# A change to a kernel

A Trainium2 kernel in raw Bass. Each change is traced through the code before it is run; then its result is given, and at the end why.

## The inputs

From the reference program:

~~~python
D_MODEL = 1024
BATCH = 1
SEQ = 256
DEPTH = 2
GRID_W = 64
CTX_LEN = 256
HEAD_DIM = 64
ROPE_BASE = 10000.0
NORM_EPS = 1e-6
GN_EPS = 1e-5
NEG_INF = -1e30
NA_HEADS = D_MODEL // HEAD_DIM // 2
NA_ROWS = 8
NA_COLS = 16
RET_HEADS = D_MODEL // HEAD_DIM // 2
RET_CHUNK = 128
W_A = NA_HEADS * HEAD_DIM
W_B = RET_HEADS * HEAD_DIM
AB_SPLITS = (W_A, 2 * W_A, 3 * W_A, 3 * W_A + W_B, 3 * W_A + 2 * W_B, 3 * W_A + 3 * W_B)
AB_IN = 3 * W_A + 4 * W_B
AB_OUT = W_A + W_B
SWA_Q_HEADS = D_MODEL // HEAD_DIM
SWA_KV_HEADS = 4
SWA_WINDOW = 128
SWA_Q_W = SWA_Q_HEADS * HEAD_DIM
SWA_KV_W = SWA_KV_HEADS * HEAD_DIM
SWA_IN = SWA_Q_W + 2 * SWA_KV_W
SWA_OUT = SWA_Q_W
PEER_HEADS = 8
PEER_KEYS = 128
PEER_EXPERTS = PEER_KEYS * PEER_KEYS
PEER_TOPK = 16
PEER_QDIM = 256
PEER_BLOCK = 128
kernel_name = 'hybrid_na_retention_swa_peer'
_drawn_inputs = setup_inputs
def setup_inputs(seed: int = 0) -> dict:
    key = jax.random.key(seed)
    ks = jax.random.split(key, 24)
    f32 = jnp.float32
    n_even = (DEPTH + 1) // 2
    n_odd = DEPTH // 2
    nrm = lambda k, shape, s: jax.random.normal(k, shape, f32) * s
    base_decay = jnp.log(-jnp.log1p(-jnp.power(2.0, -5.0 - jnp.arange(RET_HEADS, dtype=f32))))
    return {
        'x': nrm(ks[0], (BATCH, SEQ, D_MODEL), 1.0),
        'c': nrm(ks[1], (BATCH, D_MODEL), 1.0),
        'ctx': nrm(ks[2], (BATCH, CTX_LEN, D_MODEL), 1.0),
        'c_ctx': nrm(ks[3], (D_MODEL,), 1.0),
        'mod_w': nrm(ks[4], (DEPTH, D_MODEL, 6 * D_MODEL), D_MODEL ** -0.5),
        'mod_b': nrm(ks[5], (DEPTH, 6 * D_MODEL), 0.02),
        'norm1_g': 1.0 + nrm(ks[6], (DEPTH, D_MODEL), 0.02),
        'norm2_g': 1.0 + nrm(ks[7], (DEPTH, D_MODEL), 0.02),
        'ab_w_in': nrm(ks[8], (n_even, D_MODEL, AB_IN), D_MODEL ** -0.5),
        'ab_w_out': nrm(ks[9], (n_even, AB_OUT, D_MODEL), AB_OUT ** -0.5),
        'na_q_norm': 1.0 + nrm(ks[10], (n_even, HEAD_DIM), 0.02),
        'na_k_norm': 1.0 + nrm(ks[11], (n_even, HEAD_DIM), 0.02),
        'na_rpb': nrm(ks[12], (n_even, NA_HEADS, 2 * NA_ROWS - 1, 2 * NA_COLS - 1), 0.1),
        'ret_log_decay': base_decay[None, None, :] + nrm(ks[13], (n_even, 2, RET_HEADS), 0.05),
        'swa_w_in': nrm(ks[14], (n_odd, D_MODEL, SWA_IN), D_MODEL ** -0.5),
        'swa_w_out': nrm(ks[15], (n_odd, SWA_OUT, D_MODEL), SWA_OUT ** -0.5),
        'swa_q_norm': 1.0 + nrm(ks[16], (n_odd, HEAD_DIM), 0.02),
        'swa_k_norm': 1.0 + nrm(ks[17], (n_odd, HEAD_DIM), 0.02),
        'swa_sink': nrm(ks[18], (n_odd, SWA_Q_HEADS), 0.5),
        'peer_w_q': nrm(ks[19], (DEPTH, D_MODEL, PEER_HEADS * PEER_QDIM), D_MODEL ** -0.5),
        'peer_sub_keys': nrm(ks[20], (DEPTH, PEER_HEADS, 2, PEER_KEYS, PEER_QDIM // 2), (PEER_QDIM // 2) ** -0.5),
        'peer_u': nrm(ks[21], (DEPTH, PEER_EXPERTS, D_MODEL), D_MODEL ** -0.5),
        'peer_v': nrm(ks[22], (DEPTH, PEER_EXPERTS, D_MODEL), 0.5),
    }
def setup_inputs(seed=0):
    import zlib
    import numpy as np
    out = dict(_drawn_inputs(seed))
    spreads = {}
    factors = {'na_q_norm': 5.492,
     'na_k_norm': 4.765,
     'na_rpb': 3.386,
     'swa_q_norm': 8.0,
     'swa_k_norm': 8.0,
     'swa_sink': 8.0}
    for name, (base, spread) in spreads.items():
        noise = np.random.default_rng([zlib.crc32(name.encode()), seed]).standard_normal(out[name].shape)
        drawn = base * np.exp(spread * noise) if base else spread * noise
        out[name] = __import__('jax').numpy.asarray(drawn.astype(out[name].dtype))
    for name, factor in factors.items():
        out[name] = (out[name] * factor).astype(out[name].dtype)
    return out
~~~

## The kernel

This version passes the check below. Parts that the changes do not touch are left out, as marked.

~~~python
from contextlib import ExitStack
import numpy as np
import concourse.bass as bass
from concourse import mybir
ALU = mybir.AluOpType
ACT = mybir.ActivationFunctionType
AX = mybir.AxisListType.X
F32 = mybir.dt.float32
U32 = mybir.dt.uint32
P = 128
D = 1024
KC = D // P
TOK = 256
NT = 2 * TOK // P
HD = 64
# ... lines 16 to 25 left out
TOPK = 16
NU = 7
# ... lines 28 to 78 left out
def backbone(nc, a, out):
    with ExitStack() as ctx:
        def sb(name, shape, dt=F32):
            return ctx.enter_context(nc.sbuf_tensor(name, shape, dt))
        def sem(name):
            return ctx.enter_context(nc.semaphore(name))
        PASS = [(0, [2, 3]), (0, [0, 1]), (1, [0]), (1, [1])]
        NORM = [(0, [2, 3]), (0, [0, 1]), (1, [2, 3]), (1, [0]), (1, [1])]
        KIND0 = ["q", "k", "v", "rq", "rk", "rv", "gate"]
        UNITS, U_OF = [], []
        for l, tl in NORM:
# ... lines 90 to 103 left out
        ITEMS, I_OF = [], []
        for l, heads_of, tl in ((0, HEADS0, [2, 3]), (0, HEADS0, [0, 1]), (1, HEADS1, [0]), (1, KV1, [0]), (1, HEADS1, [1])):
# ... lines 106 to 108 left out
        EARLY, LATE = 2, 3
# ... lines 110 to 114 left out
        T_OF = np.cumsum([0] + [len(tl) for _, tl in PASS]).tolist()
# ... lines 116 to 119 left out
        ROW = {k: n for n, k in enumerate([(p, w) for p in range(4) for w in ("g1", "A2", "sh2", "g2")
                                           if (p, w) != (3, "g2")])}
        VEC = {"g1": 2, "sh2": 3, "A2": 4, "g2": 5}
        X = sb("resid", [P, NT, D])
# ... lines 124 to 133 left out
        sums = sb("sums", [P, 3, 16])
        late = sb("late_sums", [P, 4, 16])
        gst = sb("gn_stats", [P, 4, 2, 8])
# ... lines 137 to 151 left out
        UB = sb("u_rows", [P, NU, D])
        VB = sb("v_rows", [P, NV, D])
        H2 = sb("h2", [P, 3, D])
        AR = sb("arena", [P, 18432])
# ... lines 156 to 161 stand in the diff
        KA = view(2048, 4096, "p (w c n) -> p w c n", w=2, c=4)
        VA = view(6144, 4096, "p (w t n) -> p w t n", w=2, t=NT)
        SK = view(0, 2048, "p (h n) -> p h n", h=16)
# ... lines 165 to 168 left out
        O = view(10240, 2048, "p (t n) -> p t n", t=2)
        XN = O
        HT = view(12288, 2048, "p (k n) -> p k n", k=KC)
        M0 = 14336
        SQ = view(M0, 1024, "p (b n) -> p b n", b=2)
# ... lines 174 to 176 left out
        PT = view(M0 + 1024, 1024, "p (b k n) -> p b k n", b=2, k=4)
        NB = view(M0 + 2048, 2048, "p (b t n) -> p b t n", b=2, t=2)
        ST = view(M0, 2048, "p (b w n) -> p b w n", b=2, w=2)
        DC = view(M0 + 2048, 1024, "p (w n) -> p w n", w=2)
        DT = view(M0 + 3072, 1024, "p (w n) -> p w n", w=2)
        DC0 = UB[:, 0:4, :].rearrange("p b (h n) -> p (b h) n", h=2)
        OC = view(M0, 1024, "p (t n) -> p t n", t=2)
        ROWS0 = {"g1": VB[:, 2, :], "A2": VB[:, 3, :], "sh2": VB[:, 4, :], "g2": G2[:, :]}
        G1 = [ROWS0["g1"], AR[:, M0:M0 + 1024], AR[:, 8192:9216], AR[:, M0:M0 + 1024]]
# ... lines 186 to 197 stand in the diff
            return EARLY_W[n % NE].rearrange("p (k n) -> p k n", k=2)
        def early_acc(i):
            return VB[:, i % 2, 512:1024]
        def early_cols(i0, i1):
            return PS[:, 5 if i0 < 6 else 7, 128 + 4 * i0:128 + 4 * i1]
        QTB = view(M0, 512, "p (b n) -> p b n", b=2)
# ... lines 204 to 209 stand in the diff
        ld_mask = sem("ld_mask")
        lg_e, lg_done = sem("lg_e"), sem("lg_done")
        w_in = [sem(f"w_in{i}") for i in range(NW)]
        mod_mm, mod_row, mod_tr, mc_done = sem("mod_mm"), sem("mod_row"), sem("mod_tr"), sem("mc_done")
        row_mm, row_ev = sem("row_mm"), sem("row_ev")
        n_ms, n_rt, n_rs = sem("n_ms"), sem("n_rt"), sem("n_rs")
        n1_xn, n1_tr, n1_ev = sem("n1_xn"), sem("n1_tr"), sem("n1_ev")
        pr_half, pr_mm, pr_free, pr_sq, pr_ms = sem("pr_half"), sem("pr_mm"), sem("pr_free"), sem("pr_sq"), sem("pr_ms")
        pr_rt, pr_qn, pr_tr, pr_ev, pr_gate, pr_key = sem("pr_rt"), sem("pr_qn"), sem("pr_tr"), sem("pr_ev"), sem("pr_gate"), sem("pr_key")
        at_s, at_max, at_exp, at_tr = sem("at_s"), sem("at_max"), sem("at_exp"), sem("at_tr")
        at_pT, at_pv, at_o = sem("at_pT"), sem("at_pv"), sem("at_o")
        at_d, at_a = sem("at_d"), sem("at_a")
        nb_in = [sem(f"nb_in{i}") for i in range(2)]
# ... lines 223 to 229 stand in the diff
        pq_mm, pq_ev, ps_mm, tp_done = sem("pq_mm"), sem("pq_ev"), sem("ps_mm"), sem("tp_done")
        routed, exps_done = sem("routed"), sem("exps_done")
        u_in = [sem(f"u_in{i}") for i in range(NU)]
        v_in = [sem(f"v_in{i}") for i in range(NV1 + NU)]
        u_dot, act_done, w_ready = sem("u_dot"), sem("gelu_done"), sem("w_ready")
        sw_zero, sw_ready, idx_t = sem("sw_zero"), sem("sw_ready"), sem("idx_turned")
        v_used, tile_added, half_added, st_out = sem("v_used"), sem("tile_added"), sem("half_added"), sem("st_out")
# ... lines 237 to 253 left out
        def out_groups(p):
            nt, o0 = len(PASS[p][1]), 2 * T_OF[p]
# ... lines 256 to 270 left out
        for j in (2, 3, 4):
            in_groups(j, U_OF[j])
        out_groups(2)
        in_groups(5, U_OF[5])
        out_groups(3)
# ... lines 276 to 282 stand in the diff
            return W[:, n % NW, :].rearrange("p (k n) -> p k n", k=4 if key[0] == "wq" else 2)
        def c_norm(j):
            return [2.0] + [0.5 * len(NORM[j][1])] * 4
        def c_proj(j):
            u0, u1 = U_OF[j]
# ... lines 288 to 293 left out
        def c_out(p):
            nt = len(PASS[p][1])
            return [1.8] + [0.5, 0.5, 3.3, 4.7] * nt + [3.3, 4.7] * nt
        def c_prep(p):
            nt = len(PASS[p][1])
# ... lines 299 to 305 left out
        S1 = TOPK * 8
        c1 = c_norm(1) + c_proj(1) + c_attn(1) + c_ret(1) + c_out(1) + c_prep(1)
        c2 = c_norm(3) + c_proj(3) + c_attn(EARLY) + [1.0] * 3
# ... lines 309 to 315 stand in the diff
                  4: table_of((c_prep(2)[READY[2]:], 4 * S1 + 1, 4 * S1 + 42), (c3[:-12], 4 * S1 + 42, 4 * S1 + 6 * TOPK + 8),
                              ([1.0] * 12, 5 * S1 - 12, 5 * S1 + 84))}
# ... lines 318 to 365 left out
        def _(sp):
# ... lines 367 to 397 left out
        def _(pool):
# ... lines 399 to 447 left out
        def _(pe):
# ... lines 449 to 466 left out
            def early_sums():
                pe.wait_ge(em_one, 1)
                for i in range(8):
                    pe.wait_ge(em_sum, 8 * (i + 1))
                    if i == 6:
                        pe.wait_ge(row_ev, ROW[0, "g2"] + 1)
# ... lines 473 to 477 left out
            def mod_turn(l, b):
                if l == 1 and b == 0:
                    pe.wait_ge(row_ev, ROW[1, "g2"] + 1)
# ... lines 481 to 485 left out
                mm.then_inc(mod_tr, 1)
# ... lines 487 to 494 stand in the diff
                    pe.wait_ge(row_ev, n - 1)
                for k in range(KC):
                    mm = nc.tensor.matmul(PS[:, bank + k // 4, (k % 4) * P:(k % 4 + 1) * P],
                                          MC[l][:, v * KC + k, c:c + 1].broadcast_to([P, P]), ident, start=True, stop=True)
                mm.then_inc(row_mm, 1)
            def norm1(j):
                yield
                tl = NORM[j][1]
                nt = len(tl)
# ... lines 504 to 511 stand in the diff
                        pe.wait_ge(n1_ev, u - 1)
                    for kk in range(2):
                        for e in range(nt):
                            mm = turn(PS[:, 2 + m % 2, (kk * nt + e) * P:(kk * nt + e + 1) * P],
# ... lines 516 to 518 left out
            def proj(j):
                u0, u1 = P_OF[j]
                pe.wait_ge(n1_ev, 4 * min(j, 4) + 4)
                if j:
                    done = (0, 1, 2, 2, 2, 3)[j]
                    pe.wait_ge(pq_ev, 16 * done)
                    pe.wait_ge(tp_done, 16 * done)
                    pe.wait_ge(row_ev, ROW[done - 1, "g2"] + 1)
                if j == 4:
                    pe.wait_ge(at_max, I_OF[EARLY][1])
                    pe.wait_ge(at_o, I_OF[EARLY][1])
                    pe.wait_ge(row_ev, ROW[2, "sh2"] + 1)
# ... lines 531 to 544 stand in the diff
                                    mm.then_inc((pr_half, pr_mm)[half], 1)
                            if part == 0:
                                mm.then_inc(pr_key, 1)
                        for half in range(2 if j != 4 else 0):
# ... lines 549 to 555 stand in the diff
                                yield
                    m = u - 2
# ... lines 558 to 568 left out
            def attn(n):
                i0, i1 = I_OF[n]
                j = J_OF[n]
                pe.wait_ge(pr_ev, turned[U_OF[j][1]])
# ... lines 573 to 575 left out
                for i in range(i0, i1 + 2):
                    if i < i1:
# ... lines 578 to 582 left out
                        else:
                            q, k = Q1T[lo:lo + HD, t, h // 2, :], K1T[lo:lo + HD, h // 4, :]
                            k = k[:, 0:3 * P] if n == EARLY else k
                        if i >= 2:
                            pe.wait_ge(at_max if ITEMS[i - 2][2] < 2 else at_exp, i - 1)
                        nk = {0: TOK, EARLY: 3 * P}.get(n, 2 * TOK)
                        nc.tensor.matmul(PS[:, i % 2, 0:nk], q, k, start=True, stop=True).then_inc(at_s, 1)
                    if i0 <= i - 1 < i1:
# ... lines 591 to 597 stand in the diff
                    if i - 2 >= i0:
                        m = i - 2
                        l, h, t = ITEMS[m]
                        kts = {0: [2, 3], 1: [0, 1, 2, 3], EARLY: KEYS1[0:3], 4: KEYS1}[n]
                        pe.wait_ge(at_pT, m + 1)
                        if m >= 2:
# ... lines 604 to 610 stand in the diff
            def out_turn(q):
                pe.wait_ge(at_o, LAST_I[2] - 2 + 2 * q)
# ... lines 613 to 615 left out
            def out_part(u, half):
                pe.wait_ge(op_ev, 2 * T_OF[2] + half + 1)
                for k in range(4):
                    if k % 2 == 0:
                        w = w_wait(pe, ("out", 2, u, half, k // 2))
                    mm = nc.tensor.matmul(PS[:, u, :], HT[:, 4 * half + k, 0:P], w[:, k % 2, :], start=half + k == 0, stop=half + k == 4)
                mm.then_inc((op_half, op_mm)[half], 1)
# ... lines 623 to 677 left out
            def gate_piece(k):
                u = P_OF[0][1] + k // 2
                half = k % 2
# ... lines 681 to 688 left out
            def ret0():
                pe.wait_ge(at_o, I_OF[0][1])
                pe.wait_ge(at_exp, I_OF[0][1])
                for k in range(HEADS0 // 2 + 1):
# ... lines 693 to 702 left out
                    for m in range(2 * k - 2, 2 * k) if k else ():
                        pe.wait_ge(rt_m, m + 1)
# ... lines 705 to 710 left out
                pe.wait_ge(pr_free, U_OF[0][1])
# ... lines 712 to 714 left out
            def ret(p):
                per = p + 1
                pe.wait_ge(at_o, I_OF[p][1])
                pe.wait_ge(at_exp, I_OF[p][1])
                for h in range(HEADS0 + 1):
                    if h < HEADS0:
# ... lines 721 to 731 stand in the diff
                    if h >= 1:
                        m = h - 1
                        pe.wait_ge(rt_m, RET[p] + per * h)
# ... lines 735 to 741 stand in the diff
                    yield
                yield
            def outp(p):
                l, tl = PASS[p]
                nt, t0 = len(tl), T_OF[p]
                pe.wait_ge(at_o, LAST_I[p])
# ... lines 748 to 752 left out
                for u, (b, e) in enumerate(OUT[p]):
                    t = tl[e]
                    if u < nt:
                        if l == 0:
                            pe.wait_ge(rt_o, 2 * p + u + 1)
                        for q in range(2):
# ... lines 759 to 764 stand in the diff
                            yield
                        pe.wait_ge(op_ev, 2 * (t0 + u + 1))
                    if u == 0 and p == 0:
                        pe.wait_ge(row_ev, ROW[0, "sh2"] + 1)
                    if u >= 2:
                        pe.wait_ge(op_x, 2 * t0 + u - 1)
                    for half in range(2):
                        for k in range(4):
                            if k % 2 == 0:
                                w = w_wait(pe, ("out", p, b, half, k // 2))
                            mm = nc.tensor.matmul(PS[:, u % 2, :], HT[:, 4 * half + k, (t % 2) * P:(t % 2 + 1) * P], w[:, k % 2, :],
                                                  start=half + k == 0, stop=half + k == 4)
# ... lines 777 to 801 stand in the diff
                    pe.wait_ge(pq_ev, 16 * p + m + 1)
                    if m >= 2:
                        pe.wait_ge(tp_done, 16 * p + m - 1)
                    apart = p == 0 and m in HELD
# ... lines 806 to 826 stand in the diff
                            pe.wait_ge(pq_ev, n - 1)
                        for k in range(KC):
                            if k % 4 == 0:
                                w = w_wait(pe, ("wq", p, hp // 4, hp % 4 // 2, k // 4))
# ... lines 831 to 842 stand in the diff
                        continue
                    if s % S1 == 1 and s > 1:
                        pe.wait_ge(tile_added, s // S1)
# ... lines 846 to 875 left out
        def _(act):
# ... lines 877 to 902 left out
            def proj(j):
# ... lines 904 to 906 left out
                if j == 5:
                    act.wait_ge(ps_mm, 48)
                for u in range(u0, u1 + 2):
# ... lines 910 to 914 left out
                    if u < u1 and UNITS[u][3] in NORMED:
                        n = normed[u]
                        wd = 256 if UNITS[u][3] == "kv" else 512
# ... lines 918 to 921 left out
                        if n >= 2:
# ... lines 923 to 929 stand in the diff
                        act.wait_ge(pr_ms, n + 1)
                        nc.scalar.activation(nst[:, n % 2, 1, :], nst[:, n % 2, 0, :], ACT.Sqrt).then_inc(pr_rt, 1)
                    m = u - 2
                    if m >= u0 and UNITS[m][3] in TURNED:
# ... lines 934 to 937 left out
                        if l == 0:
                            dst = (QA[:, int(kind == "rq"), :, e * P:(e + 1) * P] if kind in ("q", "rq")
                                   else KA[:, int(kind == "rk"), :, t * P:(t + 1) * P])
                        else:
                            dst = Q1T[:, t, 4 * g:4 * g + 4, :] if kind == "q" else K1T[:, :, (t + 2) % 4 * P:((t + 2) % 4 + 1) * P]
# ... lines 943 to 945 left out
            def attn(n):
# ... lines 947 to 957 left out
                for i in range(i0, i1 + 2):
                    if i < i1:
                        _, h, t = ITEMS[i]
# ... lines 961 to 1005 left out
            def row0(which):
                n = ROW[0, which]
                bank = (0, 6)[n % 2]
# ... lines 1009 to 1032 left out
            def outp(p):
                l, tl = PASS[p]
                nt, t0 = len(tl), T_OF[p]
                yield
                for u, (b, e) in enumerate(OUT[p]):
                    t = tl[e]
                    for n in range(2 * u, 2 * u + 2) if u < nt else ():
                        q = n % 2
                        act.wait_ge(op_tr, 2 * t0 + n + 1)
                        if n == 0 and p < 3:
                            act.dma_start(SK, a["subk"][l]).then_inc(sk_in, 16)
                        nc.scalar.activation(HT[:, 4 * q:4 * q + 4, (t % 2) * P:(t % 2 + 1) * P],
                                             PS[:, 2 + q, :].rearrange("p (c n) -> p c n", c=4), ACT.Copy).then_inc(op_ev, 1)
# ... lines 1046 to 1052 left out
            def prep(p):
                l, tl = PASS[p]
                nt, t0 = len(tl), T_OF[p]
                root("n2", t0 + nt - 1, tl[-1:])
# ... lines 1057 to 1072 stand in the diff
                            act.wait_ge(ps_mm, 16 * p + hp - 1)
                        nc.scalar.activation(QTB[:, hp % 2, 0:nt * P], PS[:, hp % 2, 0:nt * P], ACT.Copy).then_inc(pq_ev, 1)
# ... lines 1075 to 1081 stand in the diff
                if g >= NR:
                    act.wait_ge(w_ready, (g - NR) // 2 + 1)
                nc.scalar.activation(EXPS[:, g % NR, :], BEST[:, g % NR, :], ACT.Exp, bias=EZ[:, 0, g % NR:g % NR + 1],
                                     accum_out=EZ[:, 1, g % NR:g % NR + 1]).then_inc(exps_done, 1)
            def spread_out(b):
# ... lines 1087 to 1091 left out
                for k in range(4):
                    into = spread_w[32 * k:32 * k + 32, b % 2, 8 * k:8 * k + 1024].rearrange("p (q x) -> p q x", q=4)[:, :, 0:232:33]
# ... lines 1094 to 1133 left out
        def _(v):
            count = [0]
            def link(ins):
                count[0] += 1
                ins.then_inc(dv, 1)
                v.wait_ge(dv, count[0])
            def rms(which, n, tl, junk):
# ... lines 1141 to 1145 left out
                nc.vector.tensor_scalar(st[:, 1, lo:hi], st[:, 0, lo:hi], 1.0 / D, 1e-6, ALU.mult, ALU.add).then_inc(n_ms, 1)
                v.wait_ge(n_rt, RMS[which, n] + 1)
                nc.vector.reciprocal(st[:, 3, lo:hi], st[:, 2, lo:hi]).then_inc(n_rs, 1)
                v.wait_ge(n_rs, RMS[which, n] + 1)
# ... lines 1150 to 1156 stand in the diff
                link(nc.vector.tensor_tensor(MC[l][:, j0:j1, :], MT(l)[:, 2 * j0:2 * j1].rearrange("p (j c) -> p j c", c=2),
                                             VC[:, 48 * l + j0:48 * l + j1].unsqueeze(2).broadcast_to([P, j1 - j0, 2]), ALU.add))
# ... lines 1159 to 1164 left out
                ins.then_inc(mc_done, 1)
# ... lines 1166 to 1195 left out
            def norm1(j):
                l, tl = NORM[j]
                nt = len(tl)
# ... lines 1199 to 1235 left out
            def free_psum(u, ins):
                ins.then_inc(pr_free, 1)
                v.wait_ge(pr_free, u + 1)
            def heads(x):
                return x.rearrange("p (h d) -> p h d", d=HD)
            def rotated(src, nh, t):
# ... lines 1242 to 1248 left out
                nc.vector.tensor_tensor(t1, s4, cos, ALU.mult)
                nc.vector.tensor_tensor(t2[:, :, 0, :], s4[:, :, 1, :], nsin, ALU.mult)
# ... lines 1251 to 1257 stand in the diff
                    dst = O[:, t % 2, 512:1024] if kind == "gate" else VA[:, int(kind == "rv"), t, :]
                    nc.vector.tensor_copy(dst, ps).then_inc(pr_free, 1)
# ... lines 1260 to 1265 left out
                if kind in ("rq", "rk"):
# ... lines 1267 to 1272 left out
                    v.wait_ge(pr_free, u + 1)
# ... lines 1274 to 1326 left out
            def attn(n):
# ... lines 1328 to 1334 left out
                for i in range(i0, i1 + 2):
                    if i < i1:
                        _, h, t = ITEMS[i]
# ... lines 1338 to 1352 left out
                    if i0 <= i - 1 < i1:
# ... lines 1354 to 1357 left out
                        nc.vector.tensor_copy(PT[:, m % 2, 0:nk // P, :], PS[:, 2 + m % 2, 0:nk].rearrange("p (k n) -> p k n", n=P))\
                          .then_inc(at_pT, 1)
                    if i - 2 >= i0:
                        m = i - 2
                        _, h, t = ITEMS[m]
                        v.wait_ge(at_pv, m + 1)
                        total = sums[:, 0, m % 16:m % 16 + 1]
# ... lines 1365 to 1376 stand in the diff
                i0, i1 = I_OF[LATE]
# ... lines 1378 to 1441 left out
            def ret(p):
                per = p + 1
                v.wait_ge(at_pv, I_OF[p][1])
                v.wait_ge(at_s, I_OF[p][1])
                if p == 1:
                    decay_arg(p, 0)
                for h in range(HEADS0 + 1):
                    if h < HEADS0:
                        v.wait_ge(rt_exp, HEADS0 * p + h + 1)
                        if p == 1:
                            link(nc.vector.tensor_tensor(DC[:, 1, :], DC[:, 1, :], DT[:, 1, :], ALU.add))
                            if h + 1 < HEADS0:
                                decay_arg(p, h + 1)
                        if h >= 2:
# ... lines 1456 to 1462 stand in the diff
                v.wait_ge(rt_m, RET[p + 1])
                v.wait_ge(pr_gate, 1)
# ... lines 1465 to 1474 stand in the diff
                    link(nc.vector.tensor_reduce(gst[:, 3, t, :], heads(DT[:, 0, :]), AX, ALU.add))
                    nc.vector.tensor_scalar(gst[:, 1, t, :], gst[:, 3, t, :], 1.0 / HD, 1e-5, ALU.mult, ALU.add).then_inc(rt_var, 1)
                def gated(t, k):
                    oc = heads(OC[:, t, :])
# ... lines 1479 to 1481 left out
                    nc.vector.tensor_tensor(O[:, t, 512:1024], OC[:, t, :], O[:, t, 512:1024], ALU.mult).then_inc(rt_o, 1)
# ... lines 1483 to 1489 left out
            def outp(p):
                l, tl = PASS[p]
                nt, t0 = len(tl), T_OF[p]
# ... lines 1493 to 1496 left out
                v.wait_ge(row_ev, ROW[p, "g1"] + 1)
                for u, (b, e) in enumerate(OUT[p]):
# ... lines 1499 to 1504 left out
                    v.wait_ge(op_mm, 2 * t0 + u + 1)
                    xs = X[:, t, b * BLK:(b + 1) * BLK]
# ... lines 1507 to 1521 stand in the diff
                nc.vector.tensor_tensor(h2, h2, SH2[p], ALU.add).then_inc(n2_h, 1)
                v.wait_ge(n2_h, T + 1)
            def prep(p):
                l, tl = PASS[p]
                nt, t0 = len(tl), T_OF[p]
# ... lines 1527 to 1530 left out
                for hp in range(17):
                    if hp >= 1:
                        m = hp - 1
                        v.wait_ge(ps_mm, 16 * p + m + 1)
# ... lines 1535 to 1559 left out
            def route_in_parts(g):
                T, h = divmod(g, 8)
# ... lines 1562 to 1642 left out
            def gathers(T0, T1_, steps):
                for slot in range(S1 * T0, S1 * T1_ + LAG):
                    steps_at(T0, slot - DVE_AFTER, steps)
                    if slot % TOPK == 1 and S1 * T0 + TOPK < slot <= S1 * T1_ + 1:
                        weigh(slot // TOPK - 1)
                    if slot % S1 == LAG and slot - S1 >= S1 * T0 and slot < S1 * T1_:
                        add_tile(slot // S1 - 1)
                    if slot >= S1 * T1_:
# ... lines 1651 to 1661 stand in the diff
                    if slot - S1 * T0 < 2:
                        next(steps)
                    if slot == S1 * T0 + 2:
                        parts = route_in_parts(8 * T0 + 1)
                    if S1 * T0 + 2 <= slot < S1 * T0 + 7:
# ... lines 1667 to 1726 left out
~~~

## The check

Each version is built for the chip and then run in the instruction-level simulator with its race detector on. The run must end, and the outputs must be finite and agree with the reference within bounds. A version can fail by a data race, a semaphore race, a deadlock, NaN or inf, wrong values, a read of memory that it has not written, or a refusal by the build. The simulator fills memory that was never written with NaN and refuses most reads of bytes that still belong to an earlier tile.

## Change 1, to the kernel above

~~~diff
--- before.py
+++ after.py
@@ -156,6 +156,7 @@
         PS = ctx.enter_context(nc.psum_tensor("ps", [P, 8, 512], F32))
         ident = TB[:, T_ID:T_ID + P]
         perm = TB[:, T_PERM:T_SUM4]
+        HP = PS[:, 4:6, :].rearrange("p b n -> p (b n)")
         def view(a0, n, pattern, **k):
             return AR[:, a0:a0 + n].rearrange(pattern, **k)
         QA = view(0, 2048, "p (w c n) -> p w c n", w=2, c=4)
@@ -186,12 +187,14 @@
         YT = view(M0 + 1024, 1024, "p (b n) -> p b n", b=2)
         A2 = [ROWS0["A2"], AR[:, M0 + 2048:M0 + 3072], AR[:, 9216:10240], AR[:, M0 + 2048:M0 + 3072]]
         SH2 = [ROWS0["sh2"]] + [AR[:, M0 + 3072:M0 + 4096]] * 3
+        def value_out(n, m):
+            return PS[:, (2 if n else 4) + m % 2, 0:HD]
         def MR(l, b):
             return VB[:, b % 2, 0:512] if l == 0 else AR[:, M0 + 2048 + 512 * (b % 2):M0 + 2560 + 512 * (b % 2)]
         def MP(l, b):
             return PS[:, 6 if l == 0 and b >= 4 else b % 2, :]
         def MT(l):
-            return PS[:, 7 if l == 0 else 5, :]
+            return PS[:, 7 if l == 0 else 2, :]
         EARLY_W = [UB[:, 4, :], UB[:, 5, :], UB[:, 6, :], VB[:, 5, :], VB[:, 6, :]]
         NE = len(EARLY_W)
         def early_w(n):
@@ -204,6 +207,8 @@
         rest_s = view(M0 + 512, 2 * P, "p (e n) -> p e n", e=2)
         HELD = range(4, 12)
         held_s = H2[:, 2, :].rearrange("p (m n) -> p m n", n=P)
+        def held_out(m):
+            return PS[:, 2 + m % 2, 2 * P:3 * P]
         HELD_SLOTS = [16 * k + j for k in range(3, 7) for j in (4, 8)]
         ld_tab, ld_c, ld_x, ld_row, ld_g = sem("ld_tab"), sem("ld_c"), sem("ld_x"), sem("ld_row"), sem("ld_g")
         setup_t, setup_sc, sc_zero, dv = sem("setup_t"), sem("setup_sc"), sem("sc_zero"), sem("dve_chain")
@@ -223,7 +228,7 @@
         rt_arg, rt_exp, rt_dc, rt_s = sem("rt_arg"), sem("rt_exp"), sem("rt_dc"), sem("rt_s")
         rt_m, rt_pv, rt_var, rt_sd, rt_o = sem("rt_m"), sem("rt_pv"), sem("rt_var"), sem("rt_sd"), sem("rt_o")
         op_tr, op_ev, op_half, op_mm, op_x = sem("op_tr"), sem("op_ev"), sem("op_half"), sem("op_mm"), sem("op_x")
-        sk_in, n2_h, n2_tr, n2_ev = sem("sk_in"), sem("n2_h"), sem("n2_tr"), sem("n2_ev")
+        sk_in, n2_h, n2_tr, n2_ev, h_home = sem("sk_in"), sem("n2_h"), sem("n2_tr"), sem("n2_ev"), sem("h_home")
         held = sem("held")
         em_in = [sem(f"em_in{i}") for i in range(5)]
         em_sum, em_mm, em_ev, em_one = sem("em_sum"), sem("em_mm"), sem("em_ev"), sem("em_one")
@@ -276,7 +281,9 @@
         place = {b[0]: n for n, b in enumerate(blocks)}
         place.update({("in", 3, KV_GROUP, half, part): place["in", 2, KV_GROUP, half, part] for half in range(2) for part in range(2)})
         OUT = [[(0, 1), (0, 0), (1, 0), (1, 1)] if len(tl) == 2 else [(0, 0), (1, 0)] for _, tl in PASS]
-        ROWS_IN_OUT = [[], ["A2", "sh2"], [], ["A2", "sh2"]]
+        ROWS_IN_OUT = [{}, {1: "A2", 2: "sh2"}, {}, {0: "A2", 1: "sh2"}]
+        def unit_bank(u):
+            return (0, 1, 4)[u % 3] if u < U_OF[0][1] else u % 2
         def w_wait(eng, key):
             n = place[key]
             eng.wait_ge(w_in[n % NW], 16 * (n // NW + 1))
@@ -309,7 +316,6 @@
         c3 = [1.8] + c_proj(5) + c_attn(4) + c_out(3) + c_prep(3)
         WINDOWS = [(0, 4), (4, 6)]
         READY = [1 + 2 * len(tl) + 5 for _, tl in PASS]
-        ROWS_TURNED = [4 * t0 + 2 * len(tl) + 2 * (e + 1) for (_, tl), t0 in zip(PASS, T_OF) for e in range(len(tl))]
         BESIDE = {0: table_of((c_prep(0)[READY[0]:], 1, 34), (c1[:-12], 34, 14 * TOPK + 8),
                               ([1.0] * 12, 2 * S1 - 10, 2 * S1 + 86), ([1.8] + [3.4] * 8 + [1.0], 2 * S1 + 86, 3 * S1 + 18),
                               (c_norm(2) + c_proj(2), 3 * S1 + 18, 3 * S1 + LAG + 4), (c2, 3 * S1 + LAG + 4, 4 * S1 + LAG - 8)),
@@ -487,8 +493,10 @@
             def row(p, which):
                 l, tl = PASS[p]
                 c, v, n = tl[0] // 2, VEC[which], ROW[p, which]
-                bank = 4 if p else (0, 6)[n % 2]
+                bank = 2 if p else (0, 6)[n % 2]
                 pe.wait_ge(mc_done, l + 2)
+                if p and which == "g2":
+                    pe.wait_ge(tp_done, 16 * (p + 1))
                 if p:
                     pe.wait_ge(row_ev, n)
                 elif n >= 2:
@@ -504,8 +512,11 @@
                 pe.wait_ge(n1_xn, XN_OF[j + 1])
                 pe.wait_ge(*[(mc_done, 1), (tp_done, 16), (tp_done, 32), (pr_ev, turned[U_OF[2][1]]),
                              (pr_ev, turned[U_OF[3][1]])][j])
+                if j == 2:
+                    pe.wait_ge(mc_done, 3)
                 if j == 4:
-                    pe.wait_ge(at_pT, I_OF[EARLY][1])
+                    pe.wait_ge(at_o, I_OF[EARLY][1])
+                    pe.wait_ge(row_ev, ROW[2, "sh2"] + 1)
                 for m in range(4):
                     u = 4 * j + m
                     if m >= 2:
@@ -531,14 +542,16 @@
                 for u in range(u0, u1 + 2):
                     if u < u1:
                         l, g, t, kind = UNITS[u]
-                        if u >= 3:
+                        if j:
+                            pe.wait_ge(pr_free, u - 1)
+                        elif u >= 3:
                             pe.wait_ge(pr_free, u - 2)
                         for part in range(2 if j == 4 else 0):
                             for half in range(2):
                                 for k in range(4):
                                     if k % 2 == 0:
                                         w = w_wait(pe, ("in", j, g, half, k // 2))
-                                    mm = nc.tensor.matmul(PS[:, ((0, 1, 4)[u % 3], 5)[part], 0:256],
+                                    mm = nc.tensor.matmul(PS[:, (unit_bank(u), 5)[part], 0:256],
                                                           HT[:, 4 * half + k, P:2 * P], w[:, k % 2, 256 * part:256 * part + 256],
                                                           start=half + k == 0, stop=half + k == 4)
                                 if part == 1:
@@ -549,7 +562,7 @@
                             for k in range(4):
                                 if k % 2 == 0:
                                     w = w_wait(pe, ("in", j, g, half, k // 2))
-                                mm = nc.tensor.matmul(PS[:, (0, 1, 4)[u % 3], :], HT[:, 4 * half + k, (t % 2) * P:(t % 2 + 1) * P],
+                                mm = nc.tensor.matmul(PS[:, unit_bank(u), :], HT[:, 4 * half + k, (t % 2) * P:(t % 2 + 1) * P],
                                                       w[:, k % 2, :], start=half + k == 0, stop=half + k == 4)
                             mm.then_inc((pr_half, pr_mm)[half], 1)
                             if half == 0:
@@ -591,7 +604,7 @@
                         m = i - 1
                         pe.wait_ge(at_exp, m + 1)
                         if m >= 2:
-                            pe.wait_ge(at_pT, m - 1)
+                            pe.wait_ge(at_o if n else at_pT, m - 1)
                         for c in range({0: 2, EARLY: 3}.get(n, 4)):
                             mm = turn(PS[:, 2 + m % 2, c * P:(c + 1) * P], PB[:, m % 2, c * P:(c + 1) * P])
                         mm.then_inc(at_tr, 1)
@@ -604,7 +617,7 @@
                             pe.wait_ge(at_o, m - 1)
                         for c, kt in enumerate(kts):
                             val = VA[:, 0, kt, h * HD:(h + 1) * HD] if l == 0 else V1[:, kt, (h // 4) * HD:(h // 4 + 1) * HD]
-                            mm = nc.tensor.matmul(PS[:, 4 + m % 2, 0:HD], PT[:, m % 2, c, :], val,
+                            mm = nc.tensor.matmul(value_out(n, m), PT[:, m % 2, c, :], val,
                                                   start=c == 0, stop=c == len(kts) - 1)
                         mm.then_inc(at_pv, 1)
                     yield
@@ -721,11 +734,11 @@
                         lo = HD * (h % 2)
                         for w in range(per):
                             n = RET[p] + per * h + w
-                            if h >= 2:
-                                pe.wait_ge(rt_m, n - 2 * per + 1)
+                            if h >= 1:
+                                pe.wait_ge(rt_m, n - per + 1)
                             k0 = 2 if (p == 0 or w == 1) else 0
                             for e in range(2):
-                                mm = nc.tensor.matmul(PS[:, 2 * (h % 2) + w, e * TOK:(e + 1) * TOK],
+                                mm = nc.tensor.matmul(PS[:, w, e * TOK:(e + 1) * TOK],
                                                       KA[lo:lo + HD, 1, h // 2, (k0 + e) * P:(k0 + e + 1) * P],
                                                       QA[lo:lo + HD, 1, h // 2, :], start=True, stop=True)
                             mm.then_inc(rt_s, 1)
@@ -735,7 +748,7 @@
                         for t in range(2):
                             todo = [(w, e, (2 if (p == 0 or w == 1) else 0) + e) for w in range(per) for e in range(2)]
                             for n, (w, e, kt) in enumerate(todo):
-                                mm = nc.tensor.matmul(PS[:, 4 + t, m * HD:(m + 1) * HD],
+                                mm = nc.tensor.matmul(PS[:, 2 + t, m * HD:(m + 1) * HD],
                                                       ST[:, m % 2, w, e * TOK + t * P:e * TOK + t * P + P],
                                                       VA[:, 1, kt, m * HD:(m + 1) * HD], start=n == 0, stop=n == len(todo) - 1)
                         mm.then_inc(rt_pv, 1)
@@ -759,6 +772,8 @@
                             n = 2 * u + q
                             if n >= 2:
                                 pe.wait_ge(op_ev, 2 * t0 + n - 1)
+                            elif n == 0 and p:
+                                pe.wait_ge(row_ev, ROW[p, "g1"] + 1)
                             for c in range(4):
                                 mm = turn(PS[:, 2 + q, c * P:(c + 1) * P], O[:, t % 2, (4 * q + c) * P:(4 * q + c + 1) * P])
                             mm.then_inc(op_tr, 1)
@@ -777,25 +792,26 @@
                         mm.then_inc((op_half, op_mm)[half], 1)
                         if half == 0:
                             yield
-                    for which in ROWS_IN_OUT[p][u:u + 1]:
-                        row(p, which)
+                    if u in ROWS_IN_OUT[p]:
+                        row(p, ROWS_IN_OUT[p][u])
                     yield
             def prep(p):
                 l, tl = PASS[p]
                 nt, t0 = len(tl), T_OF[p]
                 yield
                 pe.wait_ge(op_x, 2 * (t0 + nt))
+                pe.wait_ge(row_ev, ROW[p, "g2" if p == 0 else "sh2"] + 1)
                 for n in range(2 * nt):
                     t, q = t0 + n // 2, n % 2
                     pe.wait_ge(n2_h, t + 1)
                     if n >= 2:
-                        pe.wait_ge(n2_ev, 4 * t0 + n - 1)
+                        pe.wait_ge(n2_ev, 2 * t0 + n - 1)
                     for c in range(4):
                         mm = nc.tensor.matmul(PS[:, 2 + n % 2, c * P:(c + 1) * P],
                                               H2[:, t % 3, (4 * q + c) * P:(4 * q + c + 1) * P], perm, start=True, stop=True)
                     mm.then_inc(n2_tr, 1)
                     yield
-                pe.wait_ge(n2_ev, 4 * t0 + 2 * nt)
+                pe.wait_ge(n2_ev, 2 * (t0 + nt))
                 pe.wait_ge(sk_in, 16 * min(p + 1, 3))
                 lo = (tl[0] % 2) * P
                 def scores(m):
@@ -806,21 +822,10 @@
                     if apart and m - 2 in HELD:
                         pe.wait_ge(held, m - 2 - HELD[0] + 1)
                     for e in range(nt):
-                        mm = nc.tensor.matmul(PS[:, (4 if apart and e else 2) + m % 2, e * P:(e + 1) * P], QTB[:, m % 2, e * P:(e + 1) * P],
-                                              SK[:, m, :], start=True, stop=True)
+                        mm = nc.tensor.matmul(held_out(m) if apart and e else PS[:, 2 + m % 2, e * P:(e + 1) * P],
+                                              QTB[:, m % 2, e * P:(e + 1) * P], SK[:, m, :], start=True, stop=True)
                     mm.then_inc(ps_mm, 1)
-                def turned_rows():
-                    for n in range(2 * nt):
-                        t, q = t0 + n // 2, n % 2
-                        if n >= 2:
-                            pe.wait_ge(n2_ev, 4 * t0 + 2 * nt + n - 1)
-                        nc.tensor.matmul(PS[:, 4 + n % 2, :], perm, H2[:, t % 3, q * 512:(q + 1) * 512], start=True, stop=True).then_inc(n2_tr, 1)
                 for hp in range(17):
-                    if hp == 2:
-                        scores(1)
-                        turned_rows()
-                    if hp == 5:
-                        pe.wait_ge(n2_ev, 4 * (t0 + nt))
                     if hp < 16:
                         n = 16 * p + hp
                         if hp >= 2:
@@ -831,12 +836,21 @@
                             mm = nc.tensor.matmul(PS[:, hp % 2, 0:nt * P], w[:, k % 4, (hp % 2) * P:(hp % 2 + 1) * P],
                                                   HT[:, k, lo:lo + nt * P], start=k == 0, stop=k == KC - 1)
                         mm.then_inc(pq_mm, 1)
-                    if hp >= 1 and hp != 2:
+                    if hp >= 1:
                         scores(hp - 1)
                     yield
             def gathers(T0, T1_, steps):
+                def rows_home(T):
+                    pe.wait_ge(n2_h, T + 1)
+                    if T > T0:
+                        pe.wait_ge(u_dot, S1 * T)
+                    for e in range(2):
+                        mm = nc.tensor.matmul(PS[:, 4 + e, :], perm, H2[:, T % 3, e * 512:(e + 1) * 512], start=True, stop=True)
+                    mm.then_inc(h_home, 1)
                 pe.wait_ge(em_ev, 2)
                 for slot in range(S1 * T0, S1 * T1_ + LAG):
+                    if slot % S1 == 0 and slot < S1 * T1_:
+                        rows_home(slot // S1)
                     steps_at(T0, slot, steps)
                     s = slot - LAG
                     if s < S1 * T0 or s % 2 == 0:
@@ -923,7 +937,7 @@
                             act.wait_ge(pr_ms, n - 1)
                         if UNITS[u][0] == 1 and turned[u] >= 2:
                             act.wait_ge(pr_qn, turned[u] - 1)
-                        nc.scalar.activation(SQ[:, n % 2, 0:wd], PS[:, (0, 1, 4)[u % 3], 0:wd], ACT.Square).then_inc(pr_sq, 1)
+                        nc.scalar.activation(SQ[:, n % 2, 0:wd], PS[:, unit_bank(u), 0:wd], ACT.Square).then_inc(pr_sq, 1)
                     m = u - 1
                     if u0 <= m < u1 and UNITS[m][3] in NORMED:
                         n = normed[m]
@@ -1057,16 +1071,11 @@
                 yield
                 for n in range(2 * nt):
                     t, q = tl[n // 2], n % 2
-                    act.wait_ge(n2_tr, 4 * t0 + n + 1)
+                    act.wait_ge(n2_tr, 2 * t0 + n + 1)
                     nc.scalar.activation(HT[:, 4 * q:4 * q + 4, (t % 2) * P:(t % 2 + 1) * P],
                                          PS[:, 2 + n % 2, :].rearrange("p (c n) -> p c n", c=4), ACT.Copy).then_inc(n2_ev, 1)
                     yield
                 for hp in range(17):
-                    if hp == 2:
-                        for n in range(2 * nt):
-                            act.wait_ge(n2_tr, 4 * t0 + 2 * nt + n + 1)
-                            nc.scalar.activation(H2[:, (t0 + n // 2) % 3, n % 2 * 512:(n % 2 + 1) * 512], PS[:, 4 + n % 2, :], ACT.Copy)\
-                              .then_inc(n2_ev, 1)
                     if hp < 16:
                         act.wait_ge(pq_mm, 16 * p + hp + 1)
                         if hp >= 2:
@@ -1075,7 +1084,7 @@
                     if p == 0 and hp - 1 in HELD:
                         m = hp - 1
                         act.wait_ge(ps_mm, m + 1)
-                        nc.scalar.activation(held_s[:, m - HELD[0], :], PS[:, 4 + m % 2, P:2 * P], ACT.Copy).then_inc(held, 1)
+                        nc.scalar.activation(held_s[:, m - HELD[0], :], held_out(m), ACT.Copy).then_inc(held, 1)
                     yield
             def exps(g):
                 act.wait_ge(routed, g + 1)
@@ -1150,7 +1159,7 @@
             def row(dst, p, which):
                 n = ROW[p, which]
                 v.wait_ge(row_mm, n + 1)
-                nc.vector.tensor_copy(dst, PS[:, 4:6, :].rearrange("p b n -> p (b n)")).then_inc(row_ev, 1)
+                nc.vector.tensor_copy(dst, PS[:, 2:4, :].rearrange("p b n -> p (b n)")).then_inc(row_ev, 1)
             def mod_cols(l, b0, b1):
                 v.wait_ge(mod_tr, 12 * l + b1)
                 j0, j1 = 4 * b0, 4 * b1
@@ -1251,7 +1260,7 @@
                 return nc.vector.tensor_tensor(t2[:, :, 1, :], s4[:, :, 0, :], sin, ALU.mult)
             def part_b(u):
                 l, g, t, kind = UNITS[u]
-                ps = PS[:, (0, 1, 4)[u % 3], :]
+                ps = PS[:, unit_bank(u), :]
                 nn, nq = normed[u], turned[u]
                 if kind in ("v", "rv", "gate"):
                     v.wait_ge(pr_mm, u + 1)
@@ -1365,12 +1374,12 @@
                         into = O[:, t % 2, h * HD:(h + 1) * HD]
                         if n == EARLY:
                             nc.vector.tensor_tensor(total, total, sums[:, 2, m % 16:m % 16 + 1], ALU.add)
-                            nc.vector.tensor_copy(into, PS[:, 4 + m % 2, 0:HD]).then_inc(at_o, 1)
+                            nc.vector.tensor_copy(into, value_out(n, m)).then_inc(at_o, 1)
                         else:
                             if l == 1:
                                 link(nc.vector.tensor_tensor(total, total, sums[:, 2, m % 16:m % 16 + 1], ALU.add))
                             link(nc.vector.reciprocal(sums[:, 2, m % 16:m % 16 + 1], total))
-                            nc.vector.tensor_scalar(into, PS[:, 4 + m % 2, 0:HD], sums[:, 2, m % 16:m % 16 + 1],
+                            nc.vector.tensor_scalar(into, value_out(n, m), sums[:, 2, m % 16:m % 16 + 1],
                                                     None, ALU.mult).then_inc(at_o, 1)
                     yield
             def attn_late():
@@ -1456,7 +1465,7 @@
                             v.wait_ge(rt_pv, HEADS0 * p + h - 1)
                         for w in range(per):
                             v.wait_ge(rt_s, RET[p] + per * h + w + 1)
-                            nc.vector.tensor_tensor(ST[:, h % 2, w, :], PS[:, 2 * (h % 2) + w, :],
+                            nc.vector.tensor_tensor(ST[:, h % 2, w, :], PS[:, w, :],
                                                     DC0[:, h, :] if p == 0 else DC[:, w, :], ALU.mult).then_inc(rt_m, 1)
                     yield
                 v.wait_ge(rt_pv, HEADS0 * (p + 1))
@@ -1465,10 +1474,11 @@
                 group_norm(p)
                 yield
             def group_norm(p):
+                bank = 2 if p else 4
                 def centred(t):
-                    link(nc.vector.tensor_reduce(gst[:, 0, t, :], heads(PS[:, 4 + t, :]), AX, ALU.add))
+                    link(nc.vector.tensor_reduce(gst[:, 0, t, :], heads(PS[:, bank + t, :]), AX, ALU.add))
                     link(nc.vector.tensor_scalar(gst[:, 0, t, :], gst[:, 0, t, :], 1.0 / HD, None, ALU.mult))
-                    link(nc.vector.tensor_tensor(heads(OC[:, t, :]), heads(PS[:, 4 + t, :]),
+                    link(nc.vector.tensor_tensor(heads(OC[:, t, :]), heads(PS[:, bank + t, :]),
                                                  gst[:, 0, t, :].unsqueeze(2).broadcast_to([P, 8, HD]), ALU.subtract))
                 def variance(t):
                     link(nc.vector.tensor_tensor(DT[:, 0, :], OC[:, t, :], OC[:, t, :], ALU.mult))
@@ -1507,15 +1517,15 @@
                     link(nc.vector.tensor_tensor(YT[:, u % 2, :], PS[:, u % 2, :], G1[p][:, b * BLK:(b + 1) * BLK], ALU.mult))
                     nc.vector.tensor_tensor(xs, xs, YT[:, u % 2, :], ALU.add).then_inc(op_x, 1)
                     v.wait_ge(op_x, 2 * t0 + u + 1)
-                    for which in ROWS_IN_OUT[p][u:u + 1]:
-                        row({"A2": A2[p], "sh2": SH2[p]}[which], p, which)
+                    if u in ROWS_IN_OUT[p]:
+                        row({"A2": A2[p], "sh2": SH2[p]}[ROWS_IN_OUT[p][u]], p, ROWS_IN_OUT[p][u])
                     yield
             def norm2(p, e):
                 T, t = T_OF[p] + e, PASS[p][1][e]
                 h2 = H2[:, T % 3, :]
                 v.wait_ge(row_ev, ROW[p, "g2" if p == 0 else "sh2"] + 1)
                 if T >= 3:
-                    v.wait_ge(u_dot, S1 * (T - 2))
+                    v.wait_ge(h_home, T - 2)
                 rms("n2", T, [t], lambda t: h2)
                 link(nc.vector.scalar_tensor_tensor(out=h2, in0=X[:, t, :], scalar=st[:, 3, t:t + 1],
                                                     in1=A2[p], op0=ALU.mult, op1=ALU.mult))
@@ -1651,11 +1661,11 @@
                         continue
                     g, j = divmod(slot, TOPK)
                     if slot % S1 == 0:
-                        v.wait_ge(n2_ev, ROWS_TURNED[slot // S1])
+                        v.wait_ge(h_home, slot // S1 + 1)
                     v.wait_ge(u_in[slot % NU], 16 * (slot // NU + 1))
                     if j == 0 and g >= 2:
                         v.wait_ge(act_done, g - 1)
-                    nc.vector.tensor_tensor_reduce(UB[:, slot % NU, :], UB[:, slot % NU, :], H2[:, g // 8 % 3, :], 1.0, 0.0,
+                    nc.vector.tensor_tensor_reduce(UB[:, slot % NU, :], HP, UB[:, slot % NU, :], 1.0, 0.0,
                                                    ALU.mult, ALU.add, av_[:, 0, g % 2, j:j + 1]).then_inc(u_dot, 1)
                     if slot in HELD_SLOTS:
                         held_top(HELD[HELD_SLOTS.index(slot)])
~~~

### Trace

1. Hunks in order.
- `HP` = PSUM banks 4-5 as [128,1024].
- `value_out(n,m)`: bank 4+m%2 for n=0, else 2+m%2, columns 0:64.
- `MT(1)`: bank 5 to 2.
- `held_out(m)`: bank 2+m%2, columns 256:384.
- New semaphore `h_home`.
- `ROWS_IN_OUT` becomes a dict (p=1: u=1,2; p=3: u=0,1); `unit_bank(u)` = u%2 past group 0.
- `ROWS_TURNED` removed.
- PE `row`: bank 2 for p>0; `g2` waits `tp_done`.
- PE `norm1`: j=2 waits `mc_done` 3; j=4 waits `at_o`, `row_ev`.
- PE `proj`: `pr_free` u-1 for j>0.
- PE `attn`: turn waits `at_o` for n>0; values to `value_out`.
- PE `ret`: scores to bank w, wait n-per+1; values to 2+t.
- PE `outp`: first turn waits `row_ev` g1.
- PE `prep`: new `row_ev` wait, `n2_ev` counts halved, `turned_rows` removed.
- PE `gathers`: `rows_home` into banks 4-5.
- ACT: `unit_bank`, `n2_tr` halved, copy-back to `H2` removed, `held_out`.
- DVE: `row` banks 2:4, `part_b`, `value_out`, `ret`, `group_norm` bank, `outp`, `norm2` waits `h_home`, dot reads `HP`.

2. Legality of the dot. `tensor_tensor_reduce(UB, HP, UB, ...)` takes one PSUM input, 1024 fp32 over two banks, and one SBUF input. The Trainium skill, "PSUM — Partial Sum Buffer", allows VectorE at most one tensor input from PSUM; this is one. The old DVE `row` already read the same two-bank view. Each `rows_home` matmul writes 512 fp32, one bank. The multiply commutes, so the operand swap leaves values unchanged.

3. `rows_home` against the dot. PASS lengths 2,2,1,1 give T_OF=[0,2,4,5,6]; S1=128. `BESIDE` keys 0 and 4 indicate windows (0,4) and (4,6). T=0, slot 0: waits `n2_h`≥1, writes banks 4,5, `h_home`=1; DVE slot 0 waits `h_home`≥1. T=1, slot 128: waits `u_dot`≥128, meaning all dots of tile 0 finished; DVE waits 2. T=5: `u_dot`≥640, `h_home`=6. One increment per tile, on the last of two in-order matmuls. Is T=4 unguarded, since T==T0 skips `u_dot`? The last dot of tile 3 is slot 511 on DVE. `n2_h`≥5 is raised by `norm2(2,0)`; whether that step falls after slot 511 is set by table entry `c2` (3·128+LAG+4 to 4·128+LAG-8) and the left-out sequence. c2 holds norm(3), proj(3), attn(EARLY) and three steps; `outp(2)` and the first part of `prep(2)` (before `READY[2]`) are not in it, so they come after the first window on DVE. `n2_h`=5 then follows all dots of tile 3 in DVE program order. The increment is on a later DVE instruction, with `link` waits in `rms` between.

4. T=0 against earlier users of banks 4-5. `ret0` (left out) writes values in 4+t and `group_norm(0)` reads banks 4 and 5; both precede `norm2(0,·)` on DVE, so `n2_h`≥1 covers them. `early_cols` in bank 5 is read by `early_mod(0, 6)` on DVE, which also precedes `norm2(0,·)` there. `proj(4)` writes bank 5 (`part`=1); it follows `in_groups` j=4 with waits on `at_o` of EARLY, whose last steps lie at about slot 512+LAG-11 in window 0. Is it inside the window with dots still reading bank 5? Those steps sit at slot ≥512 if LAG≥12; `steps_at` runs them at `slot - DVE_AFTER`. LAG is left out. `proj(4)` waits `at_o` at the end of EARLY, and the three trailing steps may be `norm1(4)`. The reader of that bank-5 result against `rows_home(4)` is also left out.

5. `H2` reuse. `norm2` T=3 writes `H2[:,0]`, read by PE in `prep(0)` turns and `rows_home(0)`; wait `h_home`≥1 covers both, PE being in order. T=4: `H2[:,1]`, `h_home`≥2; T=5: `H2[:,2]`, ≥3. T=2 writes `H2[:,2]`, which is `held_s`; unchanged ordering, `held_top` at slots 52..104. Deadlock? `norm2` T=3 runs in c1 late in slots 34..232, `h_home`=1 comes at slot 0. `rows_home(2)` at slot 256 needs `n2_h`≥3, from c1's out part before slot 246; c_prep has about 1+2nt+17 entries, so the last 12 are hp steps and `norm2` is earlier.

6. `n2_tr`/`n2_ev` counts. Each pass now adds 2·nt. p=0: ACT waits 1..4; PE n=2 waits `n2_ev`≥1, then ≥4. p=1: t0=2, waits 5..8; PE n=2 waits 4+1=5, final 8. p=2: t0=4, 9,10, final 10. p=3: 11,12. Consistent. The removed block took with it the `hp==5` wait, which guarded `H2` copies and banks 4-5; neither use remains.

7. `held_out`. m=4, e=1 writes bank 2 columns 256:384, e=0 columns 0:128. ACT reads `held_out(m)` after `ps_mm`≥m+1. DVE in `prep` also waits only `v.wait_ge(ps_mm, 16*p+m+1)` and then processes the scores of m, which for e=0 lie in the same bank 2+m%2. Before, ACT read bank 4+m%2 and DVE bank 2+m%2. Now both engines are released by the same semaphore value onto the same bank, all 128 partitions. The PSUM page states that a ScalarE read and a VectorE read on one bank and quadrant collide, even on disjoint columns. Is there an order? The diff adds no DVE wait on `held` and no ACT wait on `tp_done`. DVE lines 1535-1559 are left out; in the old version DVE had no reason to wait on `held` before reading bank 2, and the diff does not touch those lines. On the printed lines the two reads at m=4..11 are unordered. Writes: `scores(6)` rewrites bank 2 after `tp_done`≥5 and `held`≥1, fine. `scores(12)` is not `apart`, writes columns 0:256 of bank 2 without a `held` wait, while ACT may read m=10 columns 256:384; but it waits `pq_ev`≥13, raised by ACT at hp=12, after the held copy of m=10 at hp=11. In-order on ACT closes that. Whether the simulator's detector reports two reads in one bank, the Trainium skill does not say.

8. `attn` n>0. Iteration i: turn of m=i-1 into bank 2+(i-1)%2 waits `at_o`≥m-1, so value m-2 was read; value m=i-2 goes to the other bank after `at_pT`≥m+1. DVE reads value m-1's bank while PE turns into bank m%2: different. `at_o` for m-2 comes at DVE iteration m, needing `at_pv` from PE iteration m; PE waits in iteration m+1. No cycle. First turn at i0 of n=1 against `pr_ev` reads: entry wait covers.

9. `ret(1)`, per=2. h=1,w=0: n=RET+2, waits RET+1, the read of bank 0 from h=0. w=1 waits RET+2. PE writes bank 0 while DVE reads bank 1. Values in banks 2,3 start after `at_o` final; DVE reads after `rt_pv` full. `row(1,"g1")` into banks 2-3 against `group_norm(1)` reads: placement left out.

10. `outp(1)`. Turns at u=0,1 use banks 2,3; rows now come after u=1 and u=2, past `op_ev`≥2(t0+2)=8. `sh2` waits `row_ev` for A2; `prep` waits for sh2's evacuation; `g2` waits `tp_done`≥32. `norm1(2)` waits `mc_done` 3 for `MT(1)`; `mod_turn(1,0)` waits ROW[1,g2]+1. `proj` u%2 with `pr_free`≥u-1 frees unit u-2.

11. Weighing. Counts agree and write hazards carry matching new waits. The open item is step 7: ACT and DVE reading one bank off the same `ps_mm` value, eight times, with no printed order between them. That is a bank conflict on hardware terms, met in `prep(0)` before later risks (steps 4, 9). Forecast: a PSUM bank conflict, with a fair chance that read-against-read goes unreported and the version passes.

Verdict before the run: it fails with a data race (chance of passing: 45 in 100).

### Result

The version failed with a data race.

~~~text
PsumBankConflict: PSUM bank conflict (core 0): DVE READ(ps) and the earlier Activation READ(ps) both use PSUM bank 2, partitions 0-31, and nothing orders them: the earlier instruction is Activation instruction #85 and engine DVE is only synchronized with Activation instructions through #82.
Prior Instruction I-12844 : ACT Activation wait:S[ps_mm]>=5 out=[dt.float32@h2_set+2048:[[3072, 128], [1, 128]]] in=[dt.float32@ps_set+1280:[[4096, 128], [1, 128]], 0, 1, 0] func=ActivationFunctionType.Copy  update:S[held]++1
Current Instruction I-14472 : DVE Max wait:S[ps_mm]>=5 out=[dt.float32@top_vals_set+64:[[768, 128], [1, 8]]] in=[dt.float32@ps_set+1024:[[4096, 128], [1, 128]]]  update:S[dve_chain]++1
~~~

## Trying a fix

Step 7 of the trace found this: `ps_mm` at 5 releases Activation #85, the `held_s` copy of m=4, and the DVE `Max`, both reading bank 2. DVE knows Activation only through #82, so it needs a `held` wait.

~~~diff
--- before.py
+++ after.py
@@ -1543,4 +1543,6 @@
                         m = hp - 1
                         v.wait_ge(ps_mm, 16 * p + m + 1)
+                        if p == 0 and m in HELD:
+                            v.wait_ge(held, m - HELD[0] + 1)
                         todo = [(PS[:, 2 + m % 2, e * P:(e + 1) * P], TOPV[:, (t0 + e) % 3, m, :], TOPI[:, (t0 + e) % 3, m, :],
                                  rest_s[:, e, :]) for e in range(1 if p == 0 and m in HELD else nt)]
~~~

The wait puts each DVE read for m=4..11 behind the copy of the same m. The next copy in that bank already follows `tp_done` through `scores(m + 2)`. ACT raises `held` in step hp=m+1, before anything DVE produces from those scores, so no cycle shows in `prep`; ACT waits in the left-out slot code could still close one. Bank clashes of steps 4 and 9 may have been hidden, yet a pass is more likely than not. Chance of passing: 68 in 100.

The patched version passed the check.

The run confirms that the added waits cure the fault: the eight held copies, m=4 to 11, now precede DVE's reads of the same m (not run on a chip). "needs a `held` wait" is too narrow: a ScalarE wait on DVE's `tp_done` is another place to order the pair. The patch gives up the overlap of the two reads and keeps the change whole. Steps 4 and 9 rest on left-out lines.

## Why change 1 failed

The rule is in the Trainium skill, "PSUM — Partial Sum Buffer": two engines on one bank and quadrant collide, reads against reads and disjoint columns included. Before the change the same waits stood, but the copy read `PS[:, 4 + m % 2, P:2 * P]`, a different bank. A chip would be harmed where the two reads overlap in time: error 1004 and mostly wrong data for colliding readers (not run).

The trace in hindsight. Step 7 decided it, with the right bank, columns, semaphore value and first trip (m=4). Its argument for `scores(12)`, through `pq_ev` 13, holds. The patched version orders that write a second time: it waits `tp_done` ≥ 11, and DVE takes the scores of m=10 only after `held` ≥ 7. The result settles step 11's doubt: the detector reports read against read. Steps 3, 4, 5 and 9 rested on left-out lines (LAG, step placement); the patched version keeps those lines unchanged and passed, so they raise no report in the simulator.

To carry over. When a change moves a PSUM result into spare columns of a bank that another engine reads, list every reader of that bank and its wait. ScalarE and VectorE released onto the same partition quadrant of one bank by the same semaphore value, with no order between them, can collide even when both only read disjoint columns.
